# Rescheduling the post-mix gate row, its gain and residual loads, and the FFN gate row sums inside the block kernel

A Trainium2 kernel in raw Bass, reviewed for correctness before it was run.

## The reference

~~~python
import jax, jax.numpy as jnp
from jax import lax
import numpy as np
D_MODEL = 2048
BATCH = 1
SEQ = 256
DEPTH = 1
GLA_HEADS = 4
GLA_DK = 128
GLA_DV = 256
GLA_RANK = 16
GLA_GATE_TEMP = 16.0
GLA_CHUNK = 64
GLA_K = GLA_HEADS * GLA_DK
GLA_V = GLA_HEADS * GLA_DV
MOBA_HEADS = 8
MOBA_HD = 128
MOBA_W = MOBA_HEADS * MOBA_HD
MOBA_BLOCK = 256
MOBA_TOPK = 3
MOBA_QCHUNK = 32
IN_SIZES = (GLA_K, GLA_K, GLA_V, GLA_V, GLA_RANK, MOBA_W, MOBA_W, MOBA_W, D_MODEL, D_MODEL)
IN_WIDTH = sum(IN_SIZES)
FFN_DIM = 5632
CONV_WIDTH = 3
N_MOD = 6
EPS = 1e-6
kernel_name = "hybrid_gla_moba_convffn_block"
def rmsnorm(x, gain):
    xf = x.astype(jnp.float32)
    y = xf * lax.rsqrt(jnp.mean(xf * xf, axis=-1, keepdims=True) + EPS) * gain.astype(jnp.float32)
    return y.astype(x.dtype)
def gla_chunked(q, k, v, log_a):
    B, S, H, dk = q.shape
    dv = v.shape[-1]
    C = GLA_CHUNK
    N = S // C
    def to_chunks(t):
        return t.reshape(B, N, C, H, t.shape[-1]).transpose(1, 0, 3, 2, 4)
    qs, ks, vs, gs = (to_chunks(t.astype(jnp.float32)) for t in (q * (dk ** -0.5), k, v, log_a))
    causal = jnp.tril(jnp.ones((C, C), dtype=bool))
    def step(state, inp):
        qc, kc, vc, gc = inp
        b = jnp.cumsum(gc, axis=2)
        o_inter = jnp.einsum('bhcd,bhde->bhce', qc * jnp.exp(b), state)
        diff = b[:, :, :, None, :] - b[:, :, None, :, :]
        decay = jnp.exp(jnp.where(causal[None, None, :, :, None], diff, -jnp.inf))
        attn = jnp.einsum('bhid,bhjd,bhijd->bhij', qc, kc, decay)
        o = o_inter + jnp.einsum('bhij,bhje->bhie', attn, vc)
        b_last = b[:, :, -1:, :]
        state = (jnp.exp(b_last[:, :, 0, :])[..., None] * state
                 + jnp.einsum('bhcd,bhce->bhde', kc * jnp.exp(b_last - b), vc))
        return state, o
    s0 = jnp.zeros((B, H, dk, dv), jnp.float32)
    _, outs = lax.scan(step, s0, (qs, ks, vs, gs))
    return outs.transpose(1, 0, 3, 2, 4).reshape(B, S, H, dv)
def moba_attention(q, k, v):
    B, S, H, hd = q.shape
    BLK = MOBA_BLOCK
    nb = -(-S // BLK)
    Sp = nb * BLK
    topk = min(MOBA_TOPK, nb - 1)
    scale = hd ** -0.5
    q = q.transpose(0, 2, 1, 3)
    pad = ((0, 0), (0, 0), (0, Sp - S), (0, 0))
    kblk = jnp.pad(k.transpose(0, 2, 1, 3), pad).reshape(B, H, nb, BLK, hd)
    vblk = jnp.pad(v.transpose(0, 2, 1, 3), pad).reshape(B, H, nb, BLK, hd)
    q_block = jnp.arange(S) // BLK
    if topk > 0:
        kmean = jnp.mean(kblk.astype(jnp.float32), axis=3)
        sblk = jnp.einsum('bhsd,bhnd->bhsn', q.astype(jnp.float32), kmean)
        past = jnp.arange(nb)[None, :] < q_block[:, None]
        sblk = jnp.where(past[None, None], sblk, -1e30)
        _, sel_idx = lax.top_k(sblk, topk)
        sel_valid = sel_idx < q_block[None, None, :, None]
    bi = jnp.arange(B)[:, None, None, None]
    hi = jnp.arange(H)[None, :, None, None]
    def chunk(ci):
        start = ci * MOBA_QCHUNK
        qc = lax.dynamic_slice_in_dim(q, start, MOBA_QCHUNK, axis=2)
        blk = start // BLK
        kown = lax.dynamic_index_in_dim(kblk, blk, axis=2, keepdims=False)
        vown = lax.dynamic_index_in_dim(vblk, blk, axis=2, keepdims=False)
        qpos = start + jnp.arange(MOBA_QCHUNK)
        kpos = blk * BLK + jnp.arange(BLK)
        s_own = jnp.einsum('bhqd,bhtd->bhqt', qc, kown).astype(jnp.float32) * scale
        s_own = jnp.where((kpos[None, :] <= qpos[:, None])[None, None], s_own, -jnp.inf)
        if topk == 0:
            p = jax.nn.softmax(s_own, axis=-1)
            return jnp.einsum('bhqt,bhtd->bhqd', p.astype(v.dtype), vown)
        idx = lax.dynamic_slice_in_dim(sel_idx, start, MOBA_QCHUNK, axis=2)
        valid = lax.dynamic_slice_in_dim(sel_valid, start, MOBA_QCHUNK, axis=2)
        ksel = kblk[bi, hi, idx]
        vsel = vblk[bi, hi, idx]
        s_sel = jnp.einsum('bhqd,bhqjtd->bhqjt', qc, ksel).astype(jnp.float32) * scale
        s_sel = jnp.where(valid[..., None], s_sel, -jnp.inf)
        s_all = jnp.concatenate([s_sel.reshape(B, H, MOBA_QCHUNK, topk * BLK), s_own], axis=-1)
        p = jax.nn.softmax(s_all, axis=-1).astype(v.dtype)
        p_sel = p[..., :topk * BLK].reshape(B, H, MOBA_QCHUNK, topk, BLK)
        p_own = p[..., topk * BLK:]
        return (jnp.einsum('bhqjt,bhqjtd->bhqd', p_sel, vsel)
                + jnp.einsum('bhqt,bhtd->bhqd', p_own, vown))
    outs = lax.map(chunk, jnp.arange(S // MOBA_QCHUNK))
    out = outs.transpose(1, 2, 0, 3, 4).reshape(B, H, S, hd)
    return out.transpose(0, 2, 1, 3).reshape(B, S, H * hd)
def token_mixer(h, w_in, w_alpha_up, b_alpha, g_head, w_gla_out, w_moba_out, w_o):
    B, S, _ = h.shape
    proj = h @ w_in
    offs = np.cumsum(IN_SIZES)[:-1].tolist()
    gq, gk, gv, gr, ga_low, mq, mk, mv, gate_a, gate_b = jnp.split(proj, offs, axis=-1)
    log_a = jax.nn.log_sigmoid((ga_low @ w_alpha_up + b_alpha).astype(jnp.float32)) / GLA_GATE_TEMP
    o_gla = gla_chunked(gq.reshape(B, S, GLA_HEADS, GLA_DK), gk.reshape(B, S, GLA_HEADS, GLA_DK),
                        gv.reshape(B, S, GLA_HEADS, GLA_DV), log_a.reshape(B, S, GLA_HEADS, GLA_DK))
    o_gla = rmsnorm(o_gla.astype(h.dtype), g_head) * jax.nn.silu(gr.reshape(B, S, GLA_HEADS, GLA_DV))
    y_a = o_gla.reshape(B, S, GLA_V) @ w_gla_out
    o_moba = moba_attention(mq.reshape(B, S, MOBA_HEADS, MOBA_HD), mk.reshape(B, S, MOBA_HEADS, MOBA_HD),
                            mv.reshape(B, S, MOBA_HEADS, MOBA_HD))
    y_b = o_moba @ w_moba_out
    merged = jax.nn.sigmoid(gate_a) * y_a + jax.nn.sigmoid(gate_b) * y_b
    return merged @ w_o
def conv_ffn(h, w_up, w_conv, b_conv, w_down):
    up = h @ w_up
    C = up.shape[-1]
    up = lax.conv_general_dilated(up, w_conv[:, None, :], window_strides=(1,),
                                  padding=[(CONV_WIDTH - 1, 0)],
                                  dimension_numbers=('NWC', 'WIO', 'NWC'),
                                  feature_group_count=C) + b_conv
    u, g = jnp.split(up, 2, axis=-1)
    return (jax.nn.gelu(g) * u) @ w_down
def setup_inputs(seed: int = 0) -> dict:
    key = jax.random.key(seed)
    ks = jax.random.split(key, 20)
    D, L = D_MODEL, DEPTH
    def w(k, shape, fan_in, s=1.0):
        return jax.random.normal(k, shape, jnp.float32) * (s * fan_in ** -0.5)
    def gain(k, shape):
        return 1.0 + 0.05 * jax.random.normal(k, shape, jnp.float32)
    return {
        "x": jax.random.normal(ks[0], (BATCH, SEQ, D), jnp.float32),
        "c": jax.random.normal(ks[1], (BATCH, D), jnp.float32),
        "w_ada": w(ks[2], (L, D, N_MOD * D), D, 0.5),
        "b_ada": 0.02 * jax.random.normal(ks[3], (L, N_MOD * D), jnp.float32),
        "g_pre_mix": gain(ks[4], (L, D)),
        "w_in": w(ks[5], (L, D, IN_WIDTH), D),
        "w_alpha_up": w(ks[6], (L, GLA_RANK, GLA_K), GLA_RANK),
        "b_alpha": 0.1 * jax.random.normal(ks[7], (L, GLA_K), jnp.float32),
        "g_gla_head": gain(ks[8], (L, GLA_DV)),
        "w_gla_out": w(ks[9], (L, GLA_V, D), GLA_V),
        "w_moba_out": w(ks[10], (L, MOBA_W, D), MOBA_W),
        "w_o": w(ks[11], (L, D, D), D),
        "g_post_mix": gain(ks[12], (L, D)),
        "g_pre_ffn": gain(ks[13], (L, D)),
        "w_up": w(ks[14], (L, D, 2 * FFN_DIM), D),
        "w_conv": w(ks[15], (L, CONV_WIDTH, 2 * FFN_DIM), CONV_WIDTH),
        "b_conv": 0.02 * jax.random.normal(ks[16], (L, 2 * FFN_DIM), jnp.float32),
        "w_down": w(ks[17], (L, FFN_DIM, D), FFN_DIM),
        "g_post_ffn": gain(ks[18], (L, D)),
    }
def reference(x, c, w_ada, b_ada, g_pre_mix, w_in, w_alpha_up, b_alpha, g_gla_head,
              w_gla_out, w_moba_out, w_o, g_post_mix, g_pre_ffn, w_up, w_conv, b_conv,
              w_down, g_post_ffn):
    for l in range(DEPTH):
        mod = jax.nn.silu(c) @ w_ada[l] + b_ada[l]
        sh1, sc1, gt1, sh2, sc2, gt2 = (m[:, None, :] for m in jnp.split(mod, N_MOD, axis=-1))
        h = rmsnorm(x, g_pre_mix[l]) * (1.0 + sc1) + sh1
        y = token_mixer(h, w_in[l], w_alpha_up[l], b_alpha[l], g_gla_head[l],
                        w_gla_out[l], w_moba_out[l], w_o[l])
        x = x + gt1 * rmsnorm(y, g_post_mix[l])
        h = rmsnorm(x, g_pre_ffn[l]) * (1.0 + sc2) + sh2
        y = conv_ffn(h, w_up[l], w_conv[l], b_conv[l], w_down[l])
        x = x + gt2 * rmsnorm(y, g_post_ffn[l])
    return x
_drawn_inputs = setup_inputs
def setup_inputs(seed=0):
    import zlib
    import numpy as np
    out = dict(_drawn_inputs(seed))
    spreads = {}
    factors = {'b_alpha': 4.361,
     'g_gla_head': 4.412,
     'g_post_mix': 3.842,
     'g_pre_ffn': 2.85,
     'b_conv': 7.648,
     'g_post_ffn': 4.078}
    for name, (base, spread) in spreads.items():
        noise = np.random.default_rng([zlib.crc32(name.encode()), seed]).standard_normal(out[name].shape)
        drawn = base * np.exp(spread * noise) if base else spread * noise
        out[name] = __import__('jax').numpy.asarray(drawn.astype(out[name].dtype))
    for name, factor in factors.items():
        out[name] = (out[name] * factor).astype(out[name].dtype)
    return out
~~~

## The kernel before

This version passed the check below.

Parts that the change does not touch are left out, as marked.

~~~python
import concourse.bass as bass
from concourse import mybir
from contextlib import ExitStack
F32 = mybir.dt.float32
F32R = mybir.dt.float32r
U8 = mybir.dt.uint8
ALU = mybir.AluOpType
ACT = mybir.ActivationFunctionType
AX = mybir.AxisListType
ds = bass.ds
P = 128
KB = 1024
def layer_kernel(nc, x, c, w_ada, b_ada, g_pre_mix, w_in, w_alpha_up, b_alpha, g_gla_head, w_gla_out,
                 w_moba_out, w_o, g_post_mix, g_pre_ffn, w_up, w_conv, b_conv, w_down, g_post_ffn, out):
    TOK, D = x.shape[1], x.shape[2]
    TT = TOK // P
    KT = D // P
    FFN = w_down.shape[1]
    FT = FFN // P
    RANK, GLA_K = w_alpha_up.shape[1], w_alpha_up.shape[2]
    DV = g_gla_head.shape[1]
    HEADS = GLA_K // P
    GLA_V = HEADS * DV
    MOBA_W = w_moba_out.shape[1]
    EPS = 1e-6
    SCALE = float(P) ** -0.5
    GATE_TEMP = 16.0
    CW = 2048
    C_GQ, C_GK, C_GV = 0, GLA_K, 2 * GLA_K
    C_GR = C_GV + GLA_V
    C_LOW = C_GR + GLA_V
    C_MQ = C_LOW + RANK
    C_MK, C_MV = C_MQ + MOBA_W, C_MQ + 2 * MOBA_W
    C_GA = C_MQ + 3 * MOBA_W
    assert (TOK, D, TT, KT, DV, HEADS, GLA_V, MOBA_W) == (256, 2048, 2, 16, 256, 4, 1024, 1024)
    HEAD_N, MERGE_N = 12, 16
    UP_ITERS = FFN // 256
    W_LOW, LOW_AT = 24, 32
    W_HEAD = 33
    W_MERGE = W_HEAD + HEADS * HEAD_N
    W_WO = W_MERGE + MERGE_N
    W_UP = W_WO + KT
    W_DOWN = W_UP + 4 * UP_ITERS
    GATE_CB = [list(range(8)), list(range(7, -1, -1))] * 2
    GATE_PAIR = [[0, 1, 2, 0, 1, 2, 0, 1], [1, 0, 2, 1, 0, 2, 1, 0]] * 2
# ... lines 46 to 56 left out
    WIDE_FROM, WIDE_TO, THREE_TO = 8, 68, 86
# ... lines 58 to 66 left out
    UNITS_H = [2, 1, 1, 1, 1, 1, 1, 2, 2, 2, 2, 2]
    UNITS_L = [2, 1, 1, 1, 1, 1, 1, 2, 2, 1, 0, 0]
    UNITS_M = [1, 1, 2, 1, 0, 2, 0, 2, 1, 2, 0, 2, 1, 1, 0, 1]
    assert sum(UNITS_3.values()) + (HEADS - 1) * sum(UNITS_H) + sum(UNITS_L) + sum(UNITS_M) == 6 * KT
    M_SH1, M_SC1, M_GT1, M_SH2, M_SC2, M_GT2 = range(6)
    PART_COL = [M_SH2 * D, M_SH2 * D + 1024, M_SC2 * D, M_SC2 * D + 1024, M_GT1 * D, M_GT1 * D + 1024, M_GT2 * D, M_GT2 * D + 1024]
    MERGE = [(0, 0, 0), (0, 1, 0), (1, 0, 0), (0, 0, 1), (1, 1, 0), (0, 1, 1), (1, 0, 1), (1, 1, 1),
# ... lines 74 to 85 left out
    with ctx:
# ... lines 87 to 89 left out
        def sem(name):
            return ctx.enter_context(nc.semaphore(name))
# ... lines 92 to 102 left out
        NCOL = 96 + 66 + 352
# ... lines 104 to 112 left out
        GA = at("GA", 100, [2, TT, D])
# ... lines 114 to 147 left out
        A = at("A", 168, [3, P])
        ot = at("ot", 169.5, [2, TOK])
        C = at("C", 171.5, [P])
# ... lines 151 to 166 left out
        ps = ctx.enter_context(nc.psum_tensor("ps", [P, 8, 512], F32))
        COL_PRE1, COL_PRE2, COL_GH, COL_CONV = 96, 128, 160, 162
        COL_CB = COL_CONV + 3 * 2 * FT
# ... lines 170 to 223 left out
        UP_FIRST = (0, 2, 1, 3)
# ... lines 225 to 228 left out
        def y_bank_done(branch, tt, b):
            if tt == 0:
                return y_done, 4 * branch + 1
            if branch:
                return y_done, 6 + b
            return (used, W_WO + KT) if b == 3 else (y_done, 2 + b)
        UP_HEAD = 3
        @block.sync
        def _(sp):
# ... lines 238 to 266 left out
                load_unit(u)
            u = KT
            for w in range(W_HEAD):
                if w >= 4:
                    sp.wait_ge(used, w - 3)
                if w == 0:
                    cs = slice(C_GA, C_GA + 512)
                    sp.dma_start(grid(0, 512)[:, 0:2, :], win[:, 0:2, cs]).then_inc(half_in, 16)
                    for k in (2, 3):
                        fill(0, grid(0, 512)[:, k, :], win[:, k, cs])
                elif w == W_LOW:
                    load_grid(w, win, 0, KT, C_LOW, P)
                else:
                    q, s = gate_at(w)
                    load_grid(w, win, 4 * q, 4, C_GA + 512 * GATE_CB[q][s], 512)
                for _k in range(2):
                    if u < 4 * KT:
                        load_unit(u)
                        u += 1
            assert u == 4 * KT
            for I in range(HEADS):
                for n in range(HEAD_N):
                    sp.wait_ge(used, W_HEAD + HEAD_N * I + n - 3)
                    load_head(I, n)
            for m, (cb, branch, half) in enumerate(MERGE):
                sp.wait_ge(used, W_MERGE + m - 3)
                load_grid(W_MERGE + m, wmo if branch else wgo, 4 * half, 4, 512 * cb, 512)
            for kt in range(KT):
                sp.wait_ge(used, W_WO + kt - 3)
                load_row(W_WO + kt, wo, kt)
                if kt == 4:
                    sp.wait_ge(oo_ready, 4)
                    sp.dma_start(x2[:, :, :], x_v).then_inc(xr_in, 16)
            def load_up(i, w, n):
                sp.wait_ge(used, 4 * i + w - 3)
                for j in range(2):
                    fill(w, grid(w, 256)[:, 4 * j:4 * j + 4, :],
                         wup[:, 8 * (n % 2) + 4 * j:8 * (n % 2) + 4 * j + 4, ds(i * 256 + (FFN if n >= 2 else 0), 256)])
            for p_, n in enumerate(UP_FIRST):
                load_up(0, W_UP + p_, n)
            with sp.Fori(1, UP_ITERS) as i:
                for n in range(4):
                    load_up(i, W_UP + n, n)
            with sp.Fori(0, FT // 4) as i:
                for n in range(4):
                    w = W_DOWN + n
                    sp.wait_ge(used, 4 * i + w - 3)
                    for j in range(2):
                        fill(w, raw[:, w % 4, 1024 * j:1024 * (j + 1)], wdn[:, ds(4 * i + n, 1), 1024 * j:1024 * (j + 1)])
            for tt in range(TT):
                for j in range(2 + 2 * tt):
                    n = D // (2 + 2 * tt)
                    cs = slice(n * j, n * (j + 1))
                    sp.wait_ge(out_ready, 2 * tt + j + 1)
                    sp.dma_start(out_v[:, tt, cs], yo[:, tt, cs]).then_inc(out_done, 16)
            sp.wait_ge(out_done, 16 * 6)
        @block.gpsimd
        def _(pool):
            step = [0]
            def made(ins):
                step[0] += 1
                ins.then_inc(pool_step, 1)
                pool.wait_ge(pool_step, step[0])
            made(pool.memset(ones[:, :], 1.0))
            made(pool.memset(eps[:, :], EPS))
            made(pool.memset(ident[:, :], 0.0))
            made(pool.affine_select(out=ident[:, :], in_=ident[:, :], compare_op=ALU.not_equal, fill=1.0, base=0,
                                    pattern=[[-1, P]], channel_multiplier=1))
            made(pool.memset(maskf[:, 0, :], 0.0))
            made(pool.memset(tri[:, :], 1.0 / GATE_TEMP))
            made(pool.affine_select(out=tri[:, :], in_=tri[:, :], compare_op=ALU.is_ge, fill=0.0, base=0,
                                    pattern=[[1, P]], channel_multiplier=-1))
            made(pool.memset(causal[:, :], 0.0))
            for tt in range(TT):
                diagonal = causal[:, TOK * tt:TOK * tt + P]
                made(pool.affine_select(out=diagonal, in_=diagonal, compare_op=ALU.is_ge, fill=-1e30, base=0,
                                        pattern=[[2 * tt - 1, P]], channel_multiplier=1 - 2 * tt))
            made(pool.memset(maskf[:, 1:8, :], 1.0))
            for lv in range(1, 7):
                r = 2 ** lv
                m = maskf[:, lv, :].rearrange("p (g r) -> p g r", r=r)
                made(pool.affine_select(out=m, in_=m, compare_op=ALU.is_ge, fill=0.0, base=0,
                                        pattern=[[-r, P // r], [0, r]], channel_multiplier=1))
                made(pool.affine_select(out=m, in_=m, compare_op=ALU.is_ge, fill=0.0, base=r - 1,
                                        pattern=[[r, P // r], [0, r]], channel_multiplier=-1))
            made(pool.affine_select(out=maskf[:, 0, :], in_=maskf[:, 0, :], compare_op=ALU.not_equal, fill=1.0, base=0,
                                    pattern=[[-1, P]], channel_multiplier=1))
            def bias_row(part, acc):
                pool.wait_ge(acc_zero, part - 3)
                pool.dma_start(acc[0:1, :], b_ada[:, PART_COL[part]:PART_COL[part] + 1024]).then_inc(bias_in, 16)
            pool.wait_ge(mod_done, 4)
            made(pool.memset(tri_back[:, :], 1.0 / GATE_TEMP))
            made(pool.affine_select(out=tri_back[:, :], in_=tri_back[:, :], compare_op=ALU.is_ge, fill=0.0, base=0,
                                    pattern=[[-1, P]], channel_multiplier=1))
            for u in range(8 * KT):
                part, t = divmod(u, KT)
                if u == 4 * KT - 2:
                    bias_row(4, acc_a)
                if u == 5 * KT - 2:
                    bias_row(5, acc_b)
                if u == 6 * KT:
                    pool.wait_ge(g_done, 2)
                    pool.dma_start(G1[:, :], g_post_mix[0].partition_broadcast(P)).then_inc(g1_in, 16)
                if u == 6 * KT + 2:
                    bias_row(6, acc_a)
                    pool.wait_ge(arr[W_UP % 4], fills(W_UP))
                    pool.wait_ge(x2_ready, 6)
                    pool.tensor_copy(hi[:, W_UP % 4, :], raw[:, W_UP % 4, :]).then_inc(hi_done, 1)
                    pool.wait_ge(h2_ready, 8)
                    pool.dma_start(G2[:, :], g_post_ffn[0].partition_broadcast(P)).then_inc(g2_in, 16)
                if u == 7 * KT + 2:
                    bias_row(7, acc_a)
                if u == WIDE_FROM:
                    pool.wait_ge(tri_done, 1)
                if last_in_slot(u) >= 0:
                    pool.wait_ge(ada_used, last_in_slot(u) + 1)
                pool.dma_start(unit_buffer(u), wada[:, t, PART_COL[part]:PART_COL[part] + 1024]).then_inc(ada_in[unit_slot(u)], 16)
        @block.scalar
        def _(act):
            steps = [0]
            def link(ins):
                steps[0] += 1
                ins.then_inc(act_step, 1)
                act.wait_ge(act_step, steps[0])
            def split_hi(w):
                act.wait_ge(arr[w % 4], fills(w))
                act.activation(hi[:, w % 4, :], raw[:, w % 4, :], ACT.Copy).then_inc(hi_done, 1)
            act.dma_start(ccol[:, :], c[0].rearrange("(p t) -> p t", t=KT)).then_inc(c_in, 16)
            act.dma_start(xn[:, :, :], x_v).then_inc(x_in, 16)
            act.wait_ge(c_in, 16)
            act.activation(scol[:, :], ccol[:, :], ACT.Silu).then_inc(scol_ready, 1)
            act.dma_start(rows[0:96, 0, :], b_ada[0].rearrange("(r p) -> r p", p=P)).then_inc(rows_in, 16)
# ... lines 399 to 448 left out
            def gate_out(w):
                q, s = gate_at(w)
                if w != W_LOW and gate_copied(q, s):
                    cb, pair = GATE_CB[q][s], GATE_PAIR[q][s]
                    act.wait_ge(used, w + 1)
                    act.activation(GA[:, cb // 4, :, 512 * (cb % 4):512 * (cb % 4 + 1)], ps[:, 2 * pair:2 * pair + 2, :],
                                   ACT.Copy).then_inc(gate_copy, 1)
            for w in range(W_HEAD):
# ... lines 457 to 461 left out
                if w == W_LOW:
                    act.wait_ge(used, w + 1)
                    act.activation(galow_x[0:RANK, :], ps[0:RANK, 7, TOK:], ACT.Copy).then_inc(low_x, 1)
                    act.activation(galow_lo[0:RANK, :], ps[LOW_AT:LOW_AT + RANK, 7, 0:TOK], ACT.Copy).then_inc(low_x, 1)
# ... lines 466 to 488 left out
            def branch_hi(chunk):
                cs = slice(4 * chunk, 4 * chunk + 4)
                act.activation(og_om[:, cs, 0:TOK], oo[:, cs, :], ACT.Copy).then_inc(oo_hi, 1)
            for I in range(HEADS):
                for n in range(HEAD_N):
# ... lines 494 to 497 left out
                    if I == HEADS - 1 and n == HEAD_N - 2:
                        act.wait_ge(used, w + 1)
                        act.wait_ge(og_f, 2)
                        branch_hi(0)
                    if n in (1, 3, 5, 9, 11):
                        g = n // 2 if n < 6 else (n - 3) // 2
                        b = 2 * group_pair(I, g)
                        act.wait_ge(used, w + 1)
                        if g == 0:
                            if I:
# ... lines 508 to 575 left out
            def gate_copy_out(k):
                act.wait_ge(g_done, k + 1)
                act.activation(gsum[:, 1024 * k:1024 * (k + 1)], ps[:, 4:6, :].rearrange("p b n -> p (b n)"), ACT.Copy).then_inc(g_copied, 1)
            for kt in range(KT - 3):
                if kt == 0:
# ... lines 581 to 635 left out
            for j in range(2):
                cs = slice(1024 * j, 1024 * (j + 1))
                act.wait_ge(x2_ready, 1 + j)
                act.activation(yt[:, 0, cs], x2[:, 0, cs], ACT.Square, accum_out=stat[:, 9 + j:10 + j]).then_inc(xsq, 1)
            x2_root(0)
            y_square(0, 1, 2)
# ... lines 642 to 666 left out
            def up_tasks(i, g, slots):
                q = 2 * i + g
                act.wait_ge(used, 4 * i + W_UP + slots)
                act.wait_ge(conv_done, q + 2)
                act.activation(cv[:, :, :], ps[:, 2 * g:2 * g + 2, TOK:], ACT.Copy).then_inc(cross5, 1)
# ... lines 672 to 679 left out
            def act_hi(kt, k):
                act.activation(asp[:, k, 0:TOK], aT[:, ds(kt, 1), :], ACT.Copy).then_inc(a_hi, 1)
            def up_pass(i, last=False, sums=None, tasks=(1, 3)):
                for n in range(4):
                    if last and n == 3:
# ... lines 685 to 691 left out
                    if sums is not None and n == 1:
                        act.wait_ge(ada_used, KT * sums + KT)
                        act.activation(asp[:, 0:2, :], acc_a[:, :].rearrange("p (b n) -> p b n", b=2), ACT.Copy).then_inc(g_hi, 1)
            up_pass(0, tasks=(2, 3))
# ... lines 696 to 704 left out
            def down_step(i, n, split):
                w = W_DOWN + n
                act.wait_ge(used, 4 * i + w + 1)
                act_hi(4 * i + n + 4, n)
                if split:
# ... lines 710 to 720 left out
        def _(dve):
            steps = [0]
            def link(ins, wait=True):
# ... lines 724 to 727 left out
                return steps[0]
            def linked(k=None):
                dve.wait_ge(dve_step, steps[0] if k is None else k)
            def split_lo(w):
                dve.wait_ge(hi_done, w + 1)
# ... lines 733 to 845 left out
            def gate_out(w):
                q, s = gate_at(w)
                if w != W_LOW and not gate_copied(q, s) and not gate_stays(q, s):
                    cb, pair = GATE_CB[q][s], GATE_PAIR[q][s]
                    g = GA[:, cb // 4, :, 512 * (cb % 4):512 * (cb % 4 + 1)]
                    dve.wait_ge(used, w + 1)
                    dve.wait_ge(gate_copy, copies_through(min(q, 1), 7))
                    dve.tensor_tensor(g, g, ps[:, 2 * pair:2 * pair + 2, :], ALU.add).then_inc(gate_add, 1)
            LAST_UNITS = (4, 12, 20)
# ... lines 855 to 939 left out
            def branch_lo(chunk):
                cs = slice(4 * chunk, 4 * chunk + 4)
                dve.wait_ge(oo_hi, chunk + 1)
                dve.tensor_tensor(og_om[:, cs, TOK:], oo[:, cs, :], og_om[:, cs, 0:TOK].bitcast(F32), ALU.subtract).then_inc(oo_ready, 1)
            for I in range(HEADS):
                for n in range(HEAD_N):
# ... lines 946 to 958 left out
                    if n == 9:
                        for hd in range(2):
                            dve.wait_ge(qk_done, 2 * I + hd + 1)
                            link(dve.tensor_tensor(ssb[:, hd, 0:3 * P], ps[:, 6 + hd, 0:3 * P], causal[:, 0:3 * P], ALU.add))
                            for qt in range(TT):
                                link(dve.reduce_max(stat[:, 16 + 2 * hd + qt:17 + 2 * hd + qt], ssb[:, hd, score_cols(qt)], AX.X),
                                     wait=hd == 1 and qt == 1)
                        dve.tensor_scalar(stat[:, 20:24], stat[:, 16:20], -SCALE, None, ALU.mult).then_inc(nb_ready, 1)
                    if n == 2:
                        a_zero = link(dve.memset(A[:, 0:3:2, :], 0.0), wait=False)
# ... lines 969 to 982 left out
                    if n in (3, 5, 11):
                        g = {3: 1, 5: 2, 11: 4}[n]
                        evacuate(I, g, {3: mqk[:, 0, :, :], 5: mqk[:, 1, :, :], 11: grt[:, :, :]}[n])
                    if n == 10 and I == HEADS - 1:
                        branch_lo(0)
                    if n == 10:
                        linked()
                        for hd in range(2):
                            for qt in range(TT):
                                v = ssb[:, hd, score_cols(qt)]
                                j = 28 + 2 * hd + qt
                                ins = dve.tensor_scalar(v, v, stat[:, j:j + 1], None, ALU.mult)
                            ins.then_inc(pn_ready, 1)
                    if I:
# ... lines 997 to 1007 left out
            def merged(cb):
                cs = slice(512 * cb, 512 * (cb + 1))
                ba, bb = merge_bank(cb, 0), merge_bank(cb, 1)
                dve.wait_ge(sig_done, 2 * cb + 2)
                dve.tensor_tensor(GA[:, 0, :, cs], GA[:, 0, :, cs], ps[:, ba:ba + 2, :], ALU.mult).then_inc(gated_y, 1)
                dve.tensor_tensor(GA[:, 1, :, cs], GA[:, 1, :, cs], ps[:, bb:bb + 2, :], ALU.mult).then_inc(gated_y, 1)
                dve.wait_ge(gated_y, 2 * cb + 2)
                dve.tensor_tensor(GA[:, 0, :, cs], GA[:, 0, :, cs], GA[:, 1, :, cs], ALU.add).then_inc(m_done, 1)
            def merged_lo(cb):
                dve.wait_ge(mt_hi, cb + 1)
# ... lines 1018 to 1021 left out
                dve.tensor_tensor(mT[:, 4 * cb:4 * cb + 4, TOK + P:], four[:, :, P:TOK][:, :, ::-1],
                                  mT[:, 4 * cb:4 * cb + 4, P:TOK].bitcast(F32), ALU.subtract).then_inc(mt_ready, 1)
            for m in range(MERGE_N):
                w = W_MERGE + m
                tail(HEADS - 1, m)
                if m == 1:
                    branch_lo(2)
                if m == 3:
                    branch_lo(3)
                if m in (5, 7, 11, 15):
                    dve.wait_ge(used, w + 1)
                    merged({5: 0, 7: 1, 11: 2, 15: 3}[m])
                if m in (7, 9, 13):
                    merged_lo({7: 0, 9: 1, 13: 2}[m])
                split_lo(w + 3)
                for k in range(UNITS_M[m]):
                    ada_unit()
            assert ada_count[0] == 6 * KT
            def gate_row(k, G, bank, sem_in):
                cs = slice(1024 * (k % 2), 1024 * (k % 2 + 1))
                dve.wait_ge(g_done, k + 1)
                dve.wait_ge(sem_in, 16)
                dve.tensor_tensor(G[:, cs], ps[:, bank:bank + 2, :].rearrange("p b n -> p (b n)"), G[:, cs], ALU.mult).then_inc(g_ready, 1)
            for kt in range(KT - 3):
                if kt == 0:
                    merged_lo(3)
                split_lo(W_WO + kt + 3)
                if kt == 2:
                    dve.wait_ge(g_done, 1)
                    zero_acc(6)
                if kt in (4, 5):
                    cs = slice(1024 * (kt - 4), 1024 * (kt - 3))
                    dve.wait_ge(g_copied, kt - 3)
                    dve.wait_ge(g1_in, 16)
                    dve.tensor_tensor(G1[:, cs], gsum[:, cs], G1[:, cs], ALU.mult).then_inc(g_ready, 1)
                    dve.tensor_copy(ones_r[:, :], ones[:, :])
                if kt == 4:
                    dve.wait_ge(part_read, 8 * HEADS)
                    link(dve.tensor_tensor(mods[:, M_SH2:M_GT2, :], mods[:, M_SH2:M_GT2, :],
                                           cols[:, M_SH2 * KT:5 * KT].rearrange("p (m k) -> p m k", m=2), ALU.add))
                    dve.scalar_tensor_tensor(mods[:, M_SC2, :], mods[:, M_SC2, :], 1.0, cols[:, COL_PRE2:COL_PRE2 + KT],
                                             ALU.add, ALU.mult).then_inc(mods_ready, 1)
            def y_sum(branch, tt):
                if tt:
                    dve.wait_ge(ysq, 8 * branch + 7)
                    link(dve.reduce_sum(stat[:, 5:6], stat[:, 36:39], AX.X))
                    dve.tensor_scalar(stat[:, 5:6], stat[:, 5:6], 1.0 / D, EPS, ALU.mult, ALU.add).then_inc(ysum, 1)
                    return
                dve.wait_ge(ysq, 8 * branch + 4 * tt + 4)
                dve.reduce_sum(stat[:, 4 + tt:5 + tt], stat[:, 32 + 4 * tt:36 + 4 * tt], AX.X).then_inc(ysum, 1)
            def y_factor(branch, tt):
                dve.wait_ge(ysqrt, TT * branch + tt + 1)
                root = stat[:, 39:40] if tt else stat[:, 4:5]
                link(dve.reciprocal(stat[:, 4 + tt:5 + tt], root))
                dve.wait_ge(y_read, 8 * branch + 4 * tt + 4)
            def gated(branch, tt, b, dst, gate):
                cs = slice(512 * b, 512 * (b + 1))
                dve.wait_ge(ysq, 8 * branch + 4 * tt + b + 1)
                dve.tensor_tensor(dst[:, tt, cs], ps[:, 4 * tt + b, :], gate[:, cs], ALU.mult).then_inc(y_read, 1)
            def mixed(dst, gated_y_, tt, cs):
                return dve.scalar_tensor_tensor(dst[:, tt, cs], gated_y_[:, tt, cs], stat[:, 4 + tt:5 + tt], x2[:, tt, cs],
                                                ALU.mult, ALU.add)
            def token_scale(tt):
                dve.wait_ge(xsqrt, tt + 2)
                link(dve.reciprocal(stat[:, 6 + tt:7 + tt], stat[:, 43:44] if tt else stat[:, 10:11]))
                dve.tensor_scalar(diag[:, tt, :], ident[:, :], stat[:, 6 + tt:7 + tt], None, ALU.mult).then_inc(diag_ready, 1)
            def h2_scale(b, js):
                k0, tt, bank, slot = h2_place(b)
# ... lines 1090 to 1106 left out
            def products(b):
                cs = slice(512 * b, 512 * (b + 1))
                dve.wait_ge(y_read, 5 + b)
                dve.tensor_tensor_reduce(junk4[:, b, :], yt[:, 1, cs], x2[:, 1, cs], 2.0 / D, 0.0, ALU.mult, ALU.add,
                                         stat[:, 44 + b:45 + b]).then_inc(cross_sum, 1)
            y_sum(0, 0)
            gated(0, 1, 0, yt, G1)
            y_factor(0, 0)
            for j in range(2):
                mixed(x2, yt, 0, slice(1024 * j, 1024 * (j + 1))).then_inc(x2_ready, 1)
            gated(0, 1, 1, yt, G1)
            products(0)
# ... lines 1119 to 1130 left out
            y_factor(0, 1)
            mixed(x2, yt, 1, slice(1536, D)).then_inc(x2_ready, 1)
            dve.wait_ge(z_sq, 3)
            link(dve.reduce_sum(stat[:, 12:13], stat[:, 40:43], AX.X))
            link(dve.scalar_tensor_tensor(stat[:, 15:16], stat[:, 12:13], stat[:, 5:6], stat[:, 13:14], ALU.mult, ALU.add))
            link(dve.scalar_tensor_tensor(stat[:, 16:17], stat[:, 15:16], stat[:, 5:6], stat[:, 14:15], ALU.mult, ALU.add))
            dve.tensor_scalar(stat[:, 7:8], stat[:, 16:17], EPS, None, ALU.max).then_inc(x2_sum, 1)
            mixed(x2, yt, 1, slice(0, 512)).then_inc(x2_ready, 1)
            token_scale(1)
            for j in (1, 2):
                mixed(x2, yt, 1, slice(512 * j, 512 * (j + 1))).then_inc(x2_ready, 1)
            dve.wait_ge(mods_ready, 5)
            h2_lo(0)
# ... lines 1144 to 1161 left out
            def row_unit(part, first, i, s):
# ... lines 1163 to 1166 left out
                dve.scalar_tensor_tensor(acc_a[:, :], ada[:, s, :], scol[:, ds(2 * i + (s - 2 * first), 1)], acc_a[:, :],
                                         ALU.mult, ALU.add).then_inc(ada_used, 1)
            def up_pass(i, last=False, row=None, sums=None, gate=None, tasks=(1, 3)):
                for n in range(4):
                    if last and n == 3:
# ... lines 1172 to 1198 left out
                    if sums is not None and n == 2:
                        dve.wait_ge(g_hi, sums - 5)
                        dve.tensor_tensor(asp[:, 2:4, :], acc_a[:, :].rearrange("p (b n) -> p b n", b=2),
                                          asp[:, 0:2, :].bitcast(F32), ALU.subtract).then_inc(g_lo, 1)
# ... lines 1203 to 1231 left out
            for j in range(2):
                mixed(yo, yo, 0, slice(1024 * j, 1024 * (j + 1))).then_inc(out_ready, 1)
            for b in range(3):
                gated(1, 1, b, yo, G2)
# ... lines 1236 to 1238 left out
            for j in range(4):
                mixed(yo, yo, 1, slice(512 * j, 512 * (j + 1))).then_inc(out_ready, 1)
        @block.tensor
        def _(pe):
            def mm(out_, lhsT, rhs, start=True, stop=True):
                return pe.matmul(out_, lhsT, rhs, start=start, stop=stop)
            def weights_still(k, acts, k0, kn, bank, remainders, before=None):
                for j in range(8):
                    if before:
# ... lines 1248 to 1255 left out
                return ins
            def tokens_still(k, acts, k0, bank, first, last, remainders, before=None):
                for j in range(4):
                    if before:
# ... lines 1260 to 1339 left out
            for w in range(W_HEAD):
                q, s = gate_at(w)
                if w == 0:
                    first_slot().then_inc(used, 1)
                    continue
                if w == W_LOW:
                    pe.wait_ge(hi_done, w + 1)
                    pe.wait_ge(lo_done, w + 1)
                    for k in range(KT):
                        if k >= 12 and k % 2 == 0:
                            pe.wait_ge(h_ready, k // 2 + 1)
                        ins = mm(ps[:, 7, :], hi[:, w % 4, P * k:P * (k + 1)], hT[:, k, :], k == 0, k == KT - 1)
                    ins.then_inc(used, 1)
                    continue
                fresh = q == 0 or s >= 3
# ... lines 1355 to 1363 left out
                tokens_still(w % 4, hT, 4 * q, 2 * GATE_PAIR[q][s], fresh, q == 3 or not gate_stays(q, s), w + 1,
                             h_is_ready if s == 0 else None).then_inc(used, 1)
                if q < 3 and s == 6:
                    if q == 0:
# ... lines 1368 to 1419 left out
            for I in range(HEADS):
                for n in range(HEAD_N):
# ... lines 1422 to 1424 left out
                    if n in (0, 2, 4, 6, 10):
                        G = 5 * I + g - 2
# ... lines 1427 to 1433 left out
                    if g == 3:
                        tokens_still(w % 4, hT, 4 * (n - 6), b, n == 6, n == 9, w + 1).then_inc(used, 1)
                    else:
                        weights_still(w % 4, hT, 8 * (n % 2), KT, b, w + 1).then_inc(used, 1)
                    if I:
                        tail(I - 1, n)
# ... lines 1440 to 1476 left out
            for m, (cb, branch, half) in enumerate(MERGE):
# ... lines 1478 to 1495 left out
                pe.wait_ge(hi_done, w + 1)
                tokens_still(w % 4, og_om, 4 * branch + 8 * half, merge_bank(cb, branch), half == 0, half == 1, w + 1).then_inc(used, 1)
                tail(HEADS - 1, m)
                if m in (6, 8, 12):
                    merged_T({6: 0, 8: 1, 12: 2}[m])
            def row_sums(acc, bank):
                for b in range(2):
                    ins = mm(ps[:, bank + b, :], ones[:, :], acc[:, 512 * b:512 * (b + 1)])
                ins.then_inc(g_done, 1)
            for kt in range(KT):
                k = (W_WO + kt) % 4
                pe.wait_ge(hi_done, W_WO + kt + 1)
                pe.wait_ge(mt_ready, kt // 4 + 1)
                if kt == 0:
                    pe.wait_ge(mt_ready, 3)
                    pe.wait_ge(gated_y, 5)
                if kt < 3:
                    one_row_tile(k, mT[:, kt, :], kt == 0, False, 0, W_WO + kt + 1)
                if kt == 1:
                    pe.wait_ge(ada_used, 5 * KT)
# ... lines 1516 to 1518 left out
                if kt == 2:
                    pe.wait_ge(ada_used, 6 * KT)
                    pe.wait_ge(g_copied, 1)
                    row_sums(acc_b, 4)
                    pe.wait_ge(mt_ready, 4)
                    one_row_tile(W_WO % 4, mT[:, 0, :], True, False, 1, W_WO + 1, (2, 3))
                    pe.wait_ge(g_copied, 2)
                    one_row_tile(W_WO % 4, mT[:, 0, :], True, False, 1, W_WO + 1, (0, 1)).then_inc(used, 1)
                    for j in (1, 2):
                        one_row_tile((W_WO + j) % 4, mT[:, j, :], False, False, 1, W_WO + j + 1).then_inc(used, 1)
                if 3 <= kt < KT - 4:
                    one_row_tile(k, mT[:, kt, :], False, False, 0, W_WO + kt + 1)
                    one_row_tile(k, mT[:, kt, :], False, False, 1, W_WO + kt + 1).then_inc(used, 1)
                if kt >= KT - 4:
                    ins = one_row_tile(k, mT[:, kt, :], False, kt == KT - 1, 0, W_WO + kt + 1)
            ins.then_inc(y_done, 1)
            for b in range(4):
                ins = last_four(b, W_WO + KT - 4, mT, KT - 4, used)
                if b < 3:
                    ins.then_inc(y_done, 1)
            def scaled_T(b):
                k0, tt, bank, slot = h2_place(b)
                for j in range(4):
                    ins = mm(ps[:, bank, P * j:P * (j + 1)], x2[:, tt, P * (k0 + j):P * (k0 + j + 1)], diag[:, tt, :])
                ins.then_inc(x2t_done[tt], 1)
            pe.wait_ge(diag_ready, 1)
            pe.wait_ge(y_read, 6)
            for b in (0, 2, 4, 6):
                scaled_T(b)
            for j in range(2):
                mm(ps[:, h2_place(1)[2], :], mT[:, 0, 0:P], mT[:, 0, :])
            pe.wait_ge(diag_ready, 2)
            pe.wait_ge(y_read, 8)
            for i, b in enumerate((1, 3, 5, 7)):
                pe.wait_ge(x2_ready, (4, 5, 6, 3)[i])
                scaled_T(b)
            def h2_is_ready(k):
                if k % 4 == 0:
                    pe.wait_ge(h2_ready, {0: 2, 4: 4, 8: 7, 12: 8}[k])
            def up_pass(i, sums=None, order=range(4)):
                for p_, n in enumerate(order):
                    g = n // 2
                    if n % 2 == 0:
                        pe.wait_ge(conv_done, 2 * i + g + 1)
                    pe.wait_ge(hi_done, 4 * i + W_UP + p_ + 1)
                    weights_still((W_UP + p_) % 4, hT, 8 * (n % 2), KT, 2 * g, 4 * i + W_UP + p_ + 1,
                                  None if order == range(4) else h2_is_ready).then_inc(used, 1)
                    if sums is not None and n == 3:
                        pe.wait_ge(g_lo, sums - 5)
                        for b in range(2):
                            bank = (4 if sums == 6 else 6) + b
                            mm(ps[:, bank, :], ones_r[:, :], asp[:, b, :], True, False)
                            ins = mm(ps[:, bank, :], ones_r[:, :], asp[:, 2 + b, :], False, True)
                        ins.then_inc(g_done, 1)
            up_pass(0, order=UP_FIRST)
            with pe.Fori(1, 8) as i:
                up_pass(i)
            up_pass(8, 6)
            with pe.Fori(9, 17) as i:
                up_pass(i)
            up_pass(17, 7)
            with pe.Fori(18, UP_ITERS) as i:
                up_pass(i)
            def down_wait(i, n):
                pe.wait_ge(hi_done, 4 * i + W_DOWN + n + 1)
                pe.wait_ge(a_ready, 4 * i + n + 1)
            for n in range(4):
                k = (W_DOWN + n) % 4
                down_wait(0, n)
                if n == 0:
                    pe.wait_ge(g_ready, 4)
                one_row_tile(k, asp[:, n, :], n == 0, False, 1, W_DOWN + n + 1)
                if n == 0:
                    pe.wait_ge(up_ready, 2 * UP_ITERS)
                one_row_tile(k, asp[:, n, :], n == 0, False, 0, W_DOWN + n + 1).then_inc(used, 1)
            with pe.Fori(1, FT // 4 - 1) as i:
                for n in range(4):
                    down_wait(i, n)
                    one_row_tile((W_DOWN + n) % 4, asp[:, n, :], False, False, 0, 4 * i + W_DOWN + n + 1)
                    one_row_tile((W_DOWN + n) % 4, asp[:, n, :], False, False, 1, 4 * i + W_DOWN + n + 1).then_inc(used, 1)
            for n in range(4):
                down_wait(FT // 4 - 1, n)
                ins = one_row_tile((W_DOWN + n) % 4, asp[:, n, :], False, n == 3, 0, W_DOWN + FT - 4 + n + 1)
            ins.then_inc(y_done, 1)
            for b in range(4):
                last_four(b, W_DOWN + FT - 4, asp, 0, None).then_inc(y_done, 1)
_INS = ["x", "c", "w_ada", "b_ada", "g_pre_mix", "w_in", "w_alpha_up", "b_alpha", "g_gla_head", "w_gla_out",
        "w_moba_out", "w_o", "g_post_mix", "g_pre_ffn", "w_up", "w_conv", "b_conv", "w_down", "g_post_ffn"]
def kernel(**inputs):
    import numpy as np
    import concourse.bacc as bacc
    from concourse.bass_utils import run_bass_kernel_spmd
    nc = bacc.Bacc("TRN2", target_bir_lowering=False, num_devices=1)
    arrays, args = {}, []
    for name in _INS:
        a = np.ascontiguousarray(inputs[name])
        arrays[f"in_{name}"] = a
        args.append(nc.dram_tensor(f"in_{name}", a.shape, mybir.dt.from_np(a.dtype), kind="ExternalInput").ap())
    args.append(nc.dram_tensor("out_0", inputs["x"].shape, F32, kind="ExternalOutput").ap())
# ... lines 1618 to 1621 left out
~~~

## The change

The change moves side work out of the early `w_o` steps, where it competes with the weight stream and can stall the engines. The residual load into `x2`, the broadcast of `g_post_mix` into `G1` and the product that forms the post-mix gate row now happen around `w_o` tile 9 instead of tile 4. In the FFN up-projection, the two row-sum matmul groups for the second gate run after the first weight slot of passes 9 and 18. They formerly ran at the end of passes 8 and 17, so TensorE no longer waits there for VectorE to finish splitting `acc_a`.

~~~diff
--- before.py
+++ after.py
@@ -293,9 +293,9 @@
                 load_grid(W_MERGE + m, wmo if branch else wgo, 4 * half, 4, 512 * cb, 512)
             for kt in range(KT):
                 sp.wait_ge(used, W_WO + kt - 3)
                 load_row(W_WO + kt, wo, kt)
-                if kt == 4:
+                if kt == 9:
                     sp.wait_ge(oo_ready, 4)
                     sp.dma_start(x2[:, :, :], x_v).then_inc(xr_in, 16)
             def load_up(i, w, n):
                 sp.wait_ge(used, 4 * i + w - 3)
@@ -364,9 +364,9 @@
                     bias_row(4, acc_a)
                 if u == 5 * KT - 2:
                     bias_row(5, acc_b)
                 if u == 6 * KT:
-                    pool.wait_ge(g_done, 2)
+                    pool.wait_ge(used, W_WO + 6)
                     pool.dma_start(G1[:, :], g_post_mix[0].partition_broadcast(P)).then_inc(g1_in, 16)
                 if u == 6 * KT + 2:
                     bias_row(6, acc_a)
                     pool.wait_ge(arr[W_UP % 4], fills(W_UP))
@@ -1048,11 +1048,11 @@
                 split_lo(W_WO + kt + 3)
                 if kt == 2:
                     dve.wait_ge(g_done, 1)
                     zero_acc(6)
-                if kt in (4, 5):
-                    cs = slice(1024 * (kt - 4), 1024 * (kt - 3))
-                    dve.wait_ge(g_copied, kt - 3)
+                if kt in (9, 10):
+                    cs = slice(1024 * (kt - 9), 1024 * (kt - 8))
+                    dve.wait_ge(g_copied, kt - 8)
                     dve.wait_ge(g1_in, 16)
                     dve.tensor_tensor(G1[:, cs], gsum[:, cs], G1[:, cs], ALU.mult).then_inc(g_ready, 1)
                     dve.tensor_copy(ones_r[:, :], ones[:, :])
                 if kt == 4:
@@ -1562,23 +1562,23 @@
                         pe.wait_ge(conv_done, 2 * i + g + 1)
                     pe.wait_ge(hi_done, 4 * i + W_UP + p_ + 1)
                     weights_still((W_UP + p_) % 4, hT, 8 * (n % 2), KT, 2 * g, 4 * i + W_UP + p_ + 1,
                                   None if order == range(4) else h2_is_ready).then_inc(used, 1)
-                    if sums is not None and n == 3:
+                    if sums is not None and n == 0:
                         pe.wait_ge(g_lo, sums - 5)
                         for b in range(2):
                             bank = (4 if sums == 6 else 6) + b
                             mm(ps[:, bank, :], ones_r[:, :], asp[:, b, :], True, False)
                             ins = mm(ps[:, bank, :], ones_r[:, :], asp[:, 2 + b, :], False, True)
                         ins.then_inc(g_done, 1)
             up_pass(0, order=UP_FIRST)
-            with pe.Fori(1, 8) as i:
+            with pe.Fori(1, 9) as i:
                 up_pass(i)
-            up_pass(8, 6)
-            with pe.Fori(9, 17) as i:
+            up_pass(9, 6)
+            with pe.Fori(10, 18) as i:
                 up_pass(i)
-            up_pass(17, 7)
-            with pe.Fori(18, UP_ITERS) as i:
+            up_pass(18, 7)
+            with pe.Fori(19, UP_ITERS) as i:
                 up_pass(i)
             def down_wait(i, n):
                 pe.wait_ge(hi_done, 4 * i + W_DOWN + n + 1)
                 pe.wait_ge(a_ready, 4 * i + n + 1)
~~~

## The check

The check is the build for the chip, then a run in the instruction-level simulator with its race detector on. The run must end, and the outputs must be finite and agree with the reference within bounds. The ways it can end:

A. it passes
B. a data race: two accesses to the same memory (SBUF, PSUM or DRAM) that nothing orders, a PSUM bank conflict among them
C. a semaphore race: a wait that different increments can meet, or an increment or clear that is not ordered with a wait and can change what the wait sees
D. deadlock or hang: instructions wait on each other for ever, whether the build finds the cycle, the simulator stops, or the run times out
E. NaN or inf turns up in an output or on the way
F. wrong values: finite, but they differ from the reference by more than the check allows
G. a read of memory that was never written or still holds another tile's data, or an access out of bounds
H. the build refuses the kernel: no space, an operand or instruction that the hardware rules do not allow, or a check of the builder such as low-precision accumulation
I. the chip stops the program with an error

## The review, before the run

**G1 load (Pool).** The wait `g_done >= 2` became `pool.wait_ge(used, W_WO + 6)`. TensorE issues `row_sums(acc_b, 4)` in `kt == 2`, before the three `used` increments of tiles 0 to 2. Tiles 3, 4 and 5 add one each, so `W_WO + 6` comes after both row sums. The Trainium skill's TensorE page says matmuls complete in program order, so the new wait implies the old one. Whatever `G1` overlays was already free at the old point.

Only TensorE increments `used`, so the wait has one possible history. Reaching it needs units below `6 * KT`, which Pool has already issued, so there is no cycle through Pool.

**G1 product (DVE).** At `kt` 9 and 10, `kt - 9` gives columns 0 and 1024, and `g_copied` is awaited at 1 and 2. The loop is `range(KT - 3)`, so both trips exist and `g_ready` still gains two.

At `kt == 9` VectorE has already done `split_lo(W_WO + 12)`. The `g1_in` it waits for needs only tiles 0 to 5, whose splits ended at `kt == 2`. There is no deadlock here.

The body of `gated` has no wait on `g_ready`. Its order follows from `split_lo(W_WO + 14)` and `split_lo(W_WO + 15)` too, which follow the product. TensorE needs those splits before `y_done`, then `ysq` follows, and `gated` waits on `ysq`. The chain still closes, with two splits to spare.

`ones_r` is now written at trips 9 and 10, long before pass 9, and `g_lo` follows it on VectorE. The `mods` block at `kt == 4` uses none of the moved data.

**x2 load (SP).** It is issued after `load_row(W_WO + 9)`, which needs `used >= W_WO + 6`, and it still waits for `oo_ready` 4. Its completion semaphore `xr_in` is unchanged. A later issue can only delay a reader that waits on it. A ScalarE wait inside the `w_o` loop would deadlock only if it stood before the split of tile 5, at `kt <= 2`; that would be far too early to be plausible.

**Row sums in the up passes (PE).** The trips are 0, 1–8, 9, 10–17, 18 and 19–21, which is all 22. `sums` stays 6 and 7, so the waits `g_lo` 1 and 2 and the increments `g_done` 3 and 4 keep their values.

At `n == 0` the group in banks 0 and 1 is still open when the sums start in banks 4/5 or 6/7. On the skill's PSUM page, a starting matmul clears written-bits only in its own bank, so the open sums survive.

**asp reuse.** `asp` is now read one slot later. Its next writer is the `sums=7` copy, which ScalarE makes much later, after `up_tasks` has waited on `used` counts past pass 9, slot 0. After pass 18 the next writer is `act_hi` for the down projection, beyond pass 20. Both are ordered by `used`.

**DVE gate rows.** `gate_row` waits `g_done` 3 and 4 at a place not shown. If it stood as early as pass 8, slot 3, TensorE would need `conv_done` 19, which is task (8, 0), run at slot 1. It would also need the splits for slot 9.0, which run three slots ahead in the visible loops. That still makes progress. `pe.wait_ge(g_ready, 4)` guards banks 4 to 7 before the down projection.

**Numerics and shapes.** Operands, dtypes and operation order inside each sum are unchanged.

**Least trusted place.** `gsum` now lives from trips 1–2 until `kt == 10`, and its address is not shown. A ScalarE write over it late in the same loop, ordered only through `arr` and `used`, would lose its order. ScalarE at trip k is ordered after VectorE trips up to about k − 5, which covered trip 5 but does not cover trip 10. Writes after `y_done` are safe. Nothing visible writes there in between.

Chances: A 88%, B 5%, C 1%, D 3%, E 0.5%, F 1.5%, G 0.5%, H 0.4%, I 0.1%.

Forecast: A

## The result

The version failed with a data race.

~~~text
RaceCondition: Single-core race (core 0)
WRITE(ones_r_74) without proper synchronization with prior op WRITE(ones_r_74) which is DVE instruction #609, but this WRITE is only synchronized with DVE instructions through #604.
Prior Instruction I-3619 : DVE TensorCopy out=[dt.float32r@ones_r_74_set:[[128, 128], [1, 128]]] in=[dt.float32@ones_62_set:[[128, 128], [1, 128]]] 
Current Instruction I-3625 : DVE TensorCopy out=[dt.float32r@ones_r_74_set:[[128, 128], [1, 128]]] in=[dt.float32@ones_62_set:[[128, 128], [1, 128]]] 
~~~

## The repair

A later version passed the same check. Against the failing version:

~~~diff
--- before.py
+++ after.py
@@ -1043,24 +1043,24 @@
                 dve.wait_ge(sem_in, 16)
                 dve.tensor_tensor(G[:, cs], ps[:, bank:bank + 2, :].rearrange("p b n -> p (b n)"), G[:, cs], ALU.mult).then_inc(g_ready, 1)
             for kt in range(KT - 3):
                 if kt == 0:
                     merged_lo(3)
                 split_lo(W_WO + kt + 3)
                 if kt == 2:
                     dve.wait_ge(g_done, 1)
                     zero_acc(6)
+                    dve.tensor_copy(ones_r[:, :], ones[:, :])
                 if kt in (9, 10):
                     cs = slice(1024 * (kt - 9), 1024 * (kt - 8))
                     dve.wait_ge(g_copied, kt - 8)
                     dve.wait_ge(g1_in, 16)
                     dve.tensor_tensor(G1[:, cs], gsum[:, cs], G1[:, cs], ALU.mult).then_inc(g_ready, 1)
-                    dve.tensor_copy(ones_r[:, :], ones[:, :])
                 if kt == 4:
                     dve.wait_ge(part_read, 8 * HEADS)
                     link(dve.tensor_tensor(mods[:, M_SH2:M_GT2, :], mods[:, M_SH2:M_GT2, :],
                                            cols[:, M_SH2 * KT:5 * KT].rearrange("p (m k) -> p m k", m=2), ALU.add))
                     dve.scalar_tensor_tensor(mods[:, M_SC2, :], mods[:, M_SC2, :], 1.0, cols[:, COL_PRE2:COL_PRE2 + KT],
                                              ALU.add, ALU.mult).then_inc(mods_ready, 1)
             def y_sum(branch, tt):
                 if tt:
                     dve.wait_ge(ysq, 8 * branch + 7)
~~~

## Which parts matter

Each of these was run through the same check:

- only the part of the repair at lines 1052 to 1052 (from `if kt in (9, 10):`) of the failing version: failed with a data race, as before
- only the part of the repair at lines 1057 to 1057 (from `dve.tensor_copy(ones_r[:, :], ones[:, :])`) of the failing version: read memory that it had not written, or went out of bounds ("RuntimeError: Attempt to read data for sbuf tensor ones_r_74 (id: 31) accessed memory that's potentially conflicting with /   - causal_116 (line 89, ")

## Why

The fault is `dve.tensor_copy(ones_r[:, :], ones[:, :])` inside the block that moved from `if kt in (4, 5):` to `if kt in (9, 10):`. It runs twice and writes all of `ones_r` each time. It increments no semaphore, so only surrounding synchronisation can order the two writes. The move took that away.

At the old place, trip 4 ran the copy and then, in code order, the `if kt == 4:` block with `link(dve.tensor_tensor(mods[...` . `link` attaches an increment and, by default, waits for it. Its body is partly left out here, but `linked` waits on `dve_step` and the printed ScalarE twin increments and waits. VectorE therefore waited for a later instruction of its own before trip 5 wrote `ones_r` again, and the first copy was covered. The old version passed.

Between trips 9 and 10 there is no `link`. The instructions after the trip 9 copy are:
- the `hi_done` wait and the subtraction of `split_lo(W_WO + 13)`;
- the waits on `g_copied` and `g1_in`;
- the `G1` product;
- the second copy.

That is six steps if `split_lo` is one wait and one operation, and it matches I-3619 to I-3625.

The limit in the message can be counted as well. In trip 10, `split_lo(W_WO + 13)` waits for ScalarE's split. That split needs the weight row, and SP loaded the row after `used >= W_WO + 10`. So TensorE had finished tile `W_WO + 9`, which needs the remainder VectorE made in trip 6.

Counting back from the first copy, #609:
- #608 is the trip 9 product;
- #607, #606 and #605 are the splits of trips 9, 8 and 7;
- #604 is the split of trip 6.

This is the "through #604" of the message. The `g_copied` wait concerns events of the early trips. The `G1` load behind `g1_in` waits for `used >= W_WO + 6`, behind Pool waits on still older events. Neither reaches further. Being on one engine is not enough for the detector.

The repair writes `ones_r` once, in trip 2, and deletes the repeated write. The deletion removes the race, since no second write is left. The insertion supplies the value that the row-sum matmuls read. The run of the insertion alone still raced, because both late copies remained. The run of the deletion alone failed on a read of `ones_r`, reported against `causal`, because nothing had filled it. Neither line of this repair passes without the other, and the hazard is gone rather than hidden.

The moved `x2` load, the `G1` load and the row sums in the up passes play no part. The repair leaves them as they are and passes. A single copy under `kt == 9` alone should also do (not run). The evidence does not show which pair the run with only the insertion reported.

## On a chip

Harm is unlikely: both copies write the same bytes from the same `ones` tile on one engine, and the only visible readers come in up passes 9 and 18, after a `g_lo` increment later on VectorE. This rests on the code; the Trainium skill's TensorE page adds that the VectorE queue is strict FIFO, and nothing shown ran on a chip.

## The review in hindsight

The review forecast A and gave B 5%. The step that went wrong is "`ones_r` is now written at trips 9 and 10, long before pass 9, and `g_lo` follows it on VectorE." It noticed two writes but ordered them only against the reader, taking for granted that two writes on one engine need nothing between them.

The next sentence, "The `mods` block at `kt == 4` uses none of the moved data", asked only about data. That block's `link(` was what ordered the trip 4 copy before the trip 5 copy, and the diff visibly left it behind.

The means to find the fault were in the review itself. Its closing section worked out that ScalarE at trip k is ordered after VectorE trips up to about k − 5. VectorE's own `hi_done` wait in trip 10 inherits the same bound, which does not reach trip 9. That reasoning was spent on `gsum`, which was not what failed.

## What to carry to other kernels

When code moves within an engine's stream, ask what synchronisation it leaves behind as well as what data it uses; a neighbouring self-wait may have been ordering it by accident. List every write of a buffer, identical repeats included, and order each against the previous write as well as against the readers. This race detector does not take program order on VectorE as ordering two overlapping writes. A loop-invariant fill of a buffer that nothing else overwrites needs one trip, and deleting a repeat requires keeping one write ordered ahead of the reader.
